# A change to a kernel

A Trainium2 kernel in raw Bass. Each change is traced through the code before it is run; then its result is given, and at the end why.

## The inputs

From the reference program:

~~~python
D_MODEL = 1024
BATCH = 1
SEQ = 512
DEPTH = 2
CHUNK = 64
Q_BLOCK = 128
N_MEM = 256
MAX_STREAM_OFFSET = 4096
LN_EPS = 1e-5
RMS_EPS = 1e-6
DA_HEAD_DIM = 64
DA_V_DIM = 2 * DA_HEAD_DIM
DA_WIDTH = D_MODEL // 2
DA_HEADS = DA_WIDTH // DA_V_DIM
DA_QK = 2 * DA_HEADS * DA_HEAD_DIM
ROPE_THETA = 10000.0
RW_HEAD_DIM = 64
RW_WIDTH = D_MODEL // 4
RW_HEADS = RW_WIDTH // RW_HEAD_DIM
RW_DECAY_RANK = 32
RW_AAA_RANK = 32
RW_GATE_RANK = 64
RW_IN = 3 * RW_WIDTH + RW_DECAY_RANK + RW_AAA_RANK + RW_GATE_RANK
RW_SPLITS = tuple(int(v) for v in np.cumsum([RW_WIDTH, RW_WIDTH, RW_WIDTH, RW_DECAY_RANK, RW_AAA_RANK]))
RW_DECAY_SCALE = math.exp(-0.5)
RW_LNX_EPS = 64e-5
S5_WIDTH = D_MODEL - DA_WIDTH - RW_WIDTH
S5_GROUP_CH = 16
S5_GROUPS = S5_WIDTH // S5_GROUP_CH
S5_STATE = 64
MIX_WIDTH = DA_WIDTH + RW_WIDTH + S5_WIDTH
IN_SIZES = (DA_QK, DA_QK, DA_WIDTH, RW_IN, S5_WIDTH)
IN_WIDTH = sum(IN_SIZES)
IN_SPLITS = tuple(int(v) for v in np.cumsum(IN_SIZES)[:-1])
~~~

The reference program's inputs, by name, type and shape:

~~~text
x: float32 [1, 512, 1024]
mem: float32 [1, 256, 1024]
positions: int32 [1, 512]
w_in: float32 [2, 1024, 2688]
da_lam_q1: float32 [2, 64]
da_lam_k1: float32 [2, 64]
da_lam_q2: float32 [2, 64]
da_lam_k2: float32 [2, 64]
da_subln_g: float32 [2, 128]
rw_mu: float32 [2, 896]
rw_w0: float32 [2, 256]
rw_w2: float32 [2, 32, 256]
rw_a0: float32 [2, 256]
rw_a2: float32 [2, 32, 256]
rw_g2: float32 [2, 64, 256]
rw_k_k: float32 [2, 256]
rw_k_a: float32 [2, 256]
rw_r_k: float32 [2, 4, 64]
rw_lnx_g: float32 [2, 256]
rw_lnx_b: float32 [2, 256]
s5_a_re: float32 [2, 16, 64]
s5_a_im: float32 [2, 16, 64]
s5_b_re: float32 [2, 16, 64, 16]
s5_b_im: float32 [2, 16, 64, 16]
s5_c_re: float32 [2, 16, 16, 64]
s5_c_im: float32 [2, 16, 16, 64]
s5_d: float32 [2, 256]
s5_log_step: float32 [2, 16]
s5_glu_w: float32 [2, 256, 256]
s5_glu_b: float32 [2, 256]
s5_out_g: float32 [2, 256]
w_out: float32 [2, 1024, 1024]
ln1_g: float32 [2, 1024]
ln1_b: float32 [2, 1024]
ca_wq: float32 [2, 1024, 1024]
ca_wkv: float32 [2, 1024, 2048]
ca_wo: float32 [2, 1024, 1024]
ln2_g: float32 [2, 1024]
ln2_b: float32 [2, 1024]
ffn_w_up: float32 [2, 1024, 5632]
ffn_conv_w: float32 [2, 3, 2816]
ffn_conv_b: float32 [2, 2816]
ffn_w_down: float32 [2, 2816, 1024]
ln3_g: float32 [2, 1024]
ln3_b: float32 [2, 1024]
~~~

## The kernel

This version passes the check below. Parts that the changes do not touch are left out, as marked.

~~~python
import math
from contextlib import ExitStack
import numpy as np
import concourse.bass as bass
from concourse import mybir
DEPTH, D, T = 2, 1024, 512
P = 128
KT, NT = D // P, T // P
DA_HEADS, DA_W = 4, 512
RW_W, RW_IN, RW_TILES = 256, 896, 7
S5_W, S5_GROUPS, S5_STATE, S5_CH = 256, 16, 64, 16
S5_TILES = S5_GROUPS * S5_STATE // P
IN_W = 3 * DA_W + RW_IN + S5_W
N_MEM, MT, MEM_HEADS = 256, 2, 4
D_FF = 2816
FT = D_FF // P
CH = 64
# ... lines 18 to 25 left out
TWO_PI_SAFE = 6.283184
# ... lines 27 to 30 left out
C_EYE = 8 * P
C_S5M = C_EYE + CH
# ... lines 33 to 38 left out
C_W = C_SC + len(SC)
LEVELS = [2, 4, 8, 16, 32]
S1 = {}
S2 = {}
# ... lines 43 to 91 left out
def build(nc, io):
# ... lines 93 to 95 left out
    with ctx:
# ... lines 97 to 99 left out
        xT = sb("xT", [P, KT, T])
# ... lines 101 to 103 left out
        ropeC, ropeS = sb("ropeC", [P, T]), sb("ropeS", [P, T])
        K = sb("consts", [P, C_W])
        lev = sb("level_masks", [P, len(LEVELS), 2, P])
        lnrow = sb("lnrow", [P, 2, D])
        col1, col2, col3 = sb("col1", [P, S1_N]), sb("col2", [P, S2_N]), sb("col3", [P, 24])
        stat = sb("stat", [P, 2, 40])
        lamc = sb("lamc", [P, 4])
        s5c = sb("s5c", [P, 24, S5_TILES])
        arena = sb("arena", [P, 24448])
        def view(at, *shape):
            n = int(np.prod(shape))
            assert at + n <= 24448, (at, n)
            v = arena[:, at:at + n]
            if len(shape) == 2:
                v = v.rearrange("p (a b) -> p a b", b=shape[1])
            if len(shape) == 3:
                v = v.rearrange("p (a b c) -> p a b c", b=shape[1], c=shape[2])
            return v
        qT, kT, vtok = view(0, 4, T), view(2048, 4, T), view(4096, NT, DA_W)
        PR = view(6144, RW_TILES, T + 2)
        uT = view(9744, 2, T)
        lrw = view(10768, RW_W)
        bn = view(11024, 2, S5_TILES, S5_CH)
        cn = view(11280, 2, 2, P)
        WK = 11792
        gluw = view(WK, 2, S5_W)
        AP_ = view(WK + 512, 4, T)
        aT = view(WK + 2560, 4, T)
        oh, osq, orr = view(WK + 4608, T), view(WK + 5120, T), view(WK + 5632, T)
# ... lines 133 to 144 stand in the diff
        rP = view(R + 7680, NCH, CH + 1)
        vT_, bT_, kT_ = (view(R + 8200 + 512 * i, NT, P) for i in range(3))
        zA = view(R + 9736, 2, NT * P)
        uw = view(R + 10760, 2, NT * P)
        rZ = view(R + 512 * 7, 2, NT * P)
        rH, rS, rG, rQ = rw["K"], rw["iP"], rw["Bh"], rw["Kh"]
        rY = uT[:, 0, :]
        assert R + 11784 <= 24448
# ... lines 153 to 163 left out
        def const(name):
            i = C_SC + list(SC).index(name)
            return K[:, i:i + 1]
        ident, ones, bones, rot = (K[:, c:c + P] for c in (C_ID, C_ONE, C_BONE, C_ROT))
# ... lines 168 to 173 left out
        S = {}
# ... lines 175 to 192 left out
        def raises(name):
            S[name].n += 1
            return S[name].h, 1
        def latest(name):
            return S[name].h, S[name].n
        def bank(g):
            return banks[groups[g][0]]
        def fills(g):
            return S[f"bank{groups[g][0]}_filled"].h, 1
        def filled(g):
            return S[f"bank{groups[g][0]}_filled"].h, groups[g][1] + 1
        def empties(g):
            return S[f"bank{groups[g][0]}_emptied"].h, 1
        def emptied(g):
            return S[f"bank{groups[g][0]}_emptied"].h, groups[g][1] + 1
        def free_for(g):
            return S[f"bank{groups[g][0]}_emptied"].h, groups[g][1]
        def chan(w, c0, n=256):
            return ("chan", w, c0, n)
# ... lines 212 to 218 stand in the diff
        chunks += [chan("ca_wq", 256 * i) for i in range(4)]
        chunks += [chan("ca_wkv", 256 * i) for i in range(4)]
        chunks += [tok("ca_wkv", 4 * i, 4, D + 512 * h) for h in range(2) for i in range(2)]
        chunks += [tok("ca_wo", 4 * i, 4, 512 * h) for h in range(2) for i in range(2)]
        for i in range(FT // 2):
            chunks += [chan("ffn_w_up", 256 * i), chan("ffn_w_up", D_FF + 256 * i)]
        chunks += [tok("ffn_w_down", 4 * i, min(4, FT - 4 * i), 0) for i in range(6)]
        def slot(c):
            v = ring[:, c % RING, :]
            kind = chunks[c]
# ... lines 229 to 242 left out
            with eng.Fori(0, DEPTH) as l:
                new_segment()
                body(l)
                rest()
        @block.tensor
# ... lines 248 to 257 stand in the diff
                return banks[b]
            mm = nc.tensor.matmul
            def next_chunk():
                c = state["chunk"]
                state["chunk"] += 1
                return c, slot(c)
            def loaded(c):
                return S[f"slot{c % RING}_loaded"].h, 16 * (c // RING + 1)
            def used_with_group(c, g):
                used[c] = filled(g)
            def used_with_step(c):
                one = raises("chunk_used")
                used[c] = latest("chunk_used")
                return one
            def transposes(g, srcs):
                ps = take_bank(g)
                pe.wait_ge(*free_for(g))
                for i, s in enumerate(srcs):
                    ins = nc.tensor.transpose(ps[:, i * P:(i + 1) * P], s, ident)
                ins.then_inc(*fills(g))
            def to_channels(tag, t):
# ... lines 279 to 284 stand in the diff
                    pe.wait_ge(*loaded(c))
                    for j in range(chunks[c][3] // P):
                        g = names.pop(0)
                        ps = take_bank(g)
                        pe.wait_ge(*free_for(g))
# ... lines 290 to 296 stand in the diff
                        g = f"{tag}{t}{h}"
                        ps = take_bank(g)
                        pe.wait_ge(*free_for(g))
                        for k in range(KT):
                            ins = mm(ps[:, :], lhs[:, k, t * P:(t + 1) * P], weights(h, k), start=k == 0, stop=k == KT - 1)
                        ins.then_inc(*fills(g))
                return g
            def four_chunks(tag, lhs):
                cs = [next_chunk() for _ in range(4)]
                for c, _ in cs:
                    pe.wait_ge(*loaded(c))
                g = project_tokens_resident(tag, lhs, lambda h, k: cs[2 * h + k // 4][1][:, k % 4, :])
                for c, _ in cs:
                    used_with_group(c, g)
            def prologue():
                fresh()
                pe.wait_ge(S["small_loaded"].h, 16 * 6)
# ... lines 314 to 346 stand in the diff
                    pe.wait_ge(*free_for(f"glu{n}"))
# ... lines 348 to 359 stand in the diff
                    h, i = todo[n]
                    for s in range(2):
                        g = f"sc{h}{i}{s}"
                        ps = take_bank(g)
                        pe.wait_ge(*free_for(g))
                        r = slice(64 * s, 64 * s + 64)
                        mm(ps[:, 0:(i + 1) * P], qT[r, h, i * P:(i + 1) * P], kT[r, h, 0:(i + 1) * P], start=True, stop=False)
                        ins = mm(ps[:, i * P + 64:(i + 1) * P], K[0:1, C_MROW:C_MROW + P], K[0:1, C_NEG:C_NEG + CH],
                                 start=False, stop=True)
                        ins.then_inc(*fills(g))
                def weights(n):
# ... lines 371 to 373 left out
                    if i == NT - 1:
# ... lines 375 to 377 left out
                        pe.wait_ge(*free_for(f"o{h}"))
                        for b in range(NT):
                            ins = mm(ps[:, b * P:T], vtok[:, b, h * P:(h + 1) * P], aT[:, b, b * P:T], start=b == 0, stop=b == NT - 1)
                        ins.then_inc(*fills(f"o{h}"))
                def norm(h):
                    pe.wait_ge(*emptied(f"o{h}"))
                    ps = take_bank(f"oss{h}")
                    pe.wait_ge(*free_for(f"oss{h}"))
                    mm(ps[:, :], ones, osq, start=True, stop=True).then_inc(*fills(f"oss{h}"))
# ... lines 387 to 539 left out
            def cross():
# ... lines 541 to 549 left out
                def weights(n):
# ... lines 551 to 553 left out
                    if i == NT - 1:
                        for ii in range(NT):
                            pe.wait_ge(*emptied(f"pT{h}{ii}"))
                        for d in range(2):
                            g = f"co{h}{d}"
                            ps = take_bank(g)
                            pe.wait_ge(*free_for(g))
                            for m in range(MT):
                                ins = mm(ps[:, :], mV[:, m, (2 * h + d) * P:(2 * h + d + 1) * P], pT2[:, m, :], start=m == 0, stop=m == 1)
                            ins.then_inc(*fills(g))
# ... lines 564 to 568 left out
            def body(l):
# ... lines 570 to 573 left out
                for i, n in enumerate((S1_N, S2_N, 24)):
                    ps = take_bank(f"sheet{i}")
                    pe.wait_ge(*free_for(f"sheet{i}"))
                    nc.tensor.transpose(ps[:, 0:n], sheet[0:n, i, :], ident[0:n, 0:n]).then_inc(*fills(f"sheet{i}"))
                ps = take_bank("cT")
                pe.wait_ge(*free_for("cT"))
                for i in range(2):
                    for ct in range(2):
                        ins = nc.tensor.transpose(ps[:, (2 * i + ct) * P:(2 * i + ct + 1) * P], cn[:, i, ct, :], ident)
                ins.then_inc(*fills("cT"))
                pe.wait_ge(S["lam_row"].h, 1)
                ps = take_bank("lam")
                pe.wait_ge(*free_for("lam"))
                mm(ps[:, 0:2], ones[0:1, :], lamr[0:1, 4, 0:2], start=True, stop=True).then_inc(*fills("lam"))
                for t in range(NT):
                    for h in range(2):
# ... lines 590 to 625 stand in the diff
                attention()
                for j in range(2):
                    rwkv(j)
                pe.wait_ge(S["hT_s5"].h, 2)
# ... lines 630 to 640 left out
                for h in range(2):
                    vs = [take_bank(f"mv{m}{h}") for m in range(MT)]
                    for m in range(MT):
                        pe.wait_ge(*free_for(f"mv{m}{h}"))
                    for half in range(2):
                        c, w = next_chunk()
                        pe.wait_ge(*loaded(c))
                        for m in range(MT):
                            for k in range(4):
                                kk = 4 * half + k
                                ins = mm(vs[m][:, :], memT[:, kk, m * P:(m + 1) * P], w[:, k, :], start=kk == 0, stop=kk == KT - 1)
                            if half:
                                ins.then_inc(*fills(f"mv{m}{h}"))
# ... lines 654 to 683 left out
                for i in range(6):
                    c, w = next_chunk()
                    pe.wait_ge(*loaded(c))
                    for t in range(NT):
                        for k in range(chunks[c][3]):
                            kk = 4 * i + k
# ... lines 690 to 707 left out
        def _(sp):
# ... lines 709 to 727 left out
            with sp.Fori(0, DEPTH) as l:
                new_segment()
                def layer_chunk(c):
                    kind = chunks[c]
# ... lines 732 to 773 left out
        def _(act):
# ... lines 775 to 789 left out
            def body(l):
# ... lines 791 to 795 left out
                def copy_out(g, dst, n=T):
                    act.wait_ge(*filled(g))
                    ps = bank(g)
                    A(dst, ps[:, 0:n], ACT.Copy).then_inc(*empties(g))
                    act.wait_ge(*emptied(g))
                def channels_out(tag, t):
                    for h in range(2):
# ... lines 803 to 805 left out
                        A(xT[:, 4 * h:4 * h + 4, t * P:(t + 1) * P], ps[:, :].rearrange("p (k t) -> p k t", k=4), ACT.Copy).then_inc(*empties(g))
                        act.wait_ge(*emptied(g))
                def layer_norm(n, t):
                    act.wait_ge(S["ln_var"].h, NT * n + t + 1)
                    v = stat[:, t % 2, 1:2]
                    A(v, v, ACT.Ln, bias=const("ln_eps")).then_inc(*raises("act_step"))
                    act.wait_ge(*latest("act_step"))
                    A(v, v, ACT.Exp, scale=-0.5).then_inc(*raises("ln_rstd"))
# ... lines 814 to 821 left out
                A(s5c[:, 0, :], col3[:, 0:8], ACT.Exp).then_inc(*raises("s5_col_a"))
                act.wait_ge(*latest("s5_col_a"))
                act.wait_ge(S["s5_col_v"].h, 2)
                A(s5c[:, 3, :], s5c[:, 1, :], ACT.Exp).then_inc(*raises("s5_col_a"))
                act.wait_ge(*latest("s5_col_a"))
                A(s5c[:, 8, :], s5c[:, 5, :], ACT.Sin).then_inc(*raises("act_step"))
                act.wait_ge(*latest("act_step"))
                A(s5c[:, 9, :], s5c[:, 5, :], ACT.Abs).then_inc(*raises("act_step"))
                act.wait_ge(*latest("act_step"))
                A(s5c[:, 9, :], s5c[:, 9, :], ACT.Sin, bias=const("half_pi"), scale=-1.0).then_inc(*raises("s5_col_a"))
                act.wait_ge(*latest("s5_col_a"))
                act.wait_ge(*filled("cT"))
                ps = bank("cT")
                A(cT[:, 0:2, :], ps[:, 0:2 * P].rearrange("p (a b) -> p a b", a=2), ACT.Copy).then_inc(*raises("act_step"))
# ... lines 836 to 867 stand in the diff
                    A(s_r[:, n, :], ps[:, :], ACT.Sigmoid, bias=col2[:, S2["s5_glu_b"][0] + n:S2["s5_glu_b"][0] + n + 1]).then_inc(*empties(f"glu{n}"))
                    act.wait_ge(*emptied(f"glu{n}"))
# ... lines 870 to 875 stand in the diff
                act.wait_ge(*latest("act_step"))
                A(yT[:, 1, :], yT[:, 0, :], ACT.Exp, scale=-0.5).then_inc(*empties("s5ss"))
                act.wait_ge(*emptied("s5ss"))
                def attn_head_out(h):
# ... lines 880 to 883 left out
                    A(oh, ps[:, :], ACT.Copy).then_inc(*raises("act_step"))
                    act.wait_ge(*latest("act_step"))
                    A(osq, ps[:, :], ACT.Square).then_inc(*empties(f"o{h}"))
                    act.wait_ge(*emptied(f"o{h}"))
                def attn_head_norm(h):
                    act.wait_ge(*filled(f"oss{h}"))
                    ps = bank(f"oss{h}")
                    A(orr, ps[:, :], ACT.Ln, bias=const("rms_eps"), scale=1.0 / P).then_inc(*empties(f"oss{h}"))
                    act.wait_ge(*emptied(f"oss{h}"))
                    A(orr, orr, ACT.Exp, scale=-0.5).then_inc(*raises("attn_rs"))
                    act.wait_ge(*latest("attn_rs"))
                def attn_weights_out(n):
# ... lines 896 to 901 left out
                    A(aT[:, 0:i + 1, i * P:(i + 1) * P], ps[:, 0:(i + 1) * P].rearrange("p (a b) -> p a b", a=i + 1), ACT.Copy).then_inc(*empties(g))
                    act.wait_ge(*emptied(g))
                for n in range(DA_HEADS * NT + 1):
                    h, i = n // NT, n % NT
                    if n < DA_HEADS * NT:
                        for s in range(2):
# ... lines 908 to 913 left out
                            A(AP_[:, 2 * (n % 2) + s, 0:(i + 1) * P], ps[:, 0:(i + 1) * P], ACT.Exp,
                                   bias=stat[:, n % 2, 4 + s:5 + s], scale=0.125, accum_out=stat[:, n % 2, 6 + s:7 + s]).then_inc(*empties(g))
# ... lines 916 to 1065 left out
        def _(dve):
            V = nc.vector
            tt, ts, stt = V.tensor_tensor, V.tensor_scalar, V.scalar_tensor_tensor
            mult, add, sub = ALU.mult, ALU.add, ALU.subtract
# ... lines 1070 to 1085 left out
                V.tensor_copy(posf, posr.bitcast(i32)).then_inc(*raises("dve_step"))
# ... lines 1087 to 1090 left out
            def body(l):
# ... lines 1092 to 1142 left out
                rho, sn, cs = s[3], s[8], s[9]
                tt(s[10], rho, cs, mult).then_inc(*raises("dve_step"))
                dve.wait_ge(*latest("dve_step"))
                ts(s[10], s[10], -1.0, None, add).then_inc(*raises("dve_step"))
# ... lines 1147 to 1153 left out
                tt(s[12], s[12], s[13], add).then_inc(*raises("dve_step"))
                dve.wait_ge(*latest("dve_step"))
                V.reciprocal(s[12], s[12]).then_inc(*raises("dve_step"))
# ... lines 1157 to 1161 left out
                tt(s[13], s[13], s[14], add).then_inc(*raises("dve_step"))
# ... lines 1163 to 1168 left out
                dve.wait_ge(*latest("dve_step"))
                tt(s[14], s[14], s[15], sub).then_inc(*raises("dve_step"))
                dve.wait_ge(*latest("dve_step"))
                tt(s[14], s[14], s[12], mult).then_inc(*raises("dve_step"))
                dve.wait_ge(*latest("dve_step"))
# ... lines 1174 to 1270 stand in the diff
                    tt(zT[:, n, :], zT[:, n, :], s_r[:, n, :], mult).then_inc(*raises("s5_g"))
                    dve.wait_ge(*latest("s5_g"))
                dve.wait_ge(*emptied("s5ss"))
                dve.wait_ge(*filled(f"v{NT - 1}"))
                for ct in range(2):
                    g0 = S2["s5_out_g"][0] + ct
                    stt(hT[:, 6 + ct, :], zT[:, ct, :], col2[:, g0:g0 + 1], yT[:, 1, :], mult, mult).then_inc(*raises("hT_s5"))
                    dve.wait_ge(*latest("hT_s5"))
                def head_out(h):
                    dve.wait_ge(S["attn_rs"].h, h + 1)
                    stt(hT[:, h, :], oh, lamc[:, 2:3], orr, mult, mult).then_inc(*raises("hT_da"))
                    dve.wait_ge(*latest("hT_da"))
                for n in range(DA_HEADS * NT):
# ... lines 1284 to 1286 left out
                    for b in range(2):
                        dve.wait_ge(*filled(f"sc{h}{i}{b}"))
                        ps = bank(f"sc{h}{i}{b}")
                        V.reduce_max(st[:, 8 + b:9 + b], ps[:, 0:w], AX.X).then_inc(*raises("dve_step"))
                        dve.wait_ge(*latest("dve_step"))
                        ts(st[:, 4 + b:5 + b], st[:, 8 + b:9 + b], -0.125, None, mult).then_inc(*raises("attn_max"))
# ... lines 1293 to 1295 left out
                    V.reciprocal(st[:, 6:8], st[:, 6:8]).then_inc(*raises("dve_step"))
# ... lines 1297 to 1325 left out
                        V.tensor_tensor_scan(rP[:, c, 1:], t0[:, c * CH:(c + 1) * CH], zero, 1.0, mult, add).then_inc(*raises("dve_step"))
# ... lines 1327 to 1479 left out
                for i in range(FT):
# ... lines 1481 to 1484 left out
                    ts(fc, a[:, 2:T + 2], w(2), col1[:, 3 * FT + i:3 * FT + i + 1], mult, add).then_inc(*raises("dve_step"))
                    dve.wait_ge(*latest("dve_step"))
                    stt(fc, a[:, 1:T + 1], w(1), fc, mult, add).then_inc(*raises("dve_step"))
                    dve.wait_ge(*latest("dve_step"))
                    stt(fc, a[:, 0:T], w(0), fc, mult, add).then_inc(*raises("ffn_c"))
# ... lines 1490 to 1495 left out
                for t in range(NT):
# ... lines 1497 to 1499 left out
                    stt(xx, xx, ALPHA, ps[:, :], mult, add).then_inc(*empties(f"dn{t}0"))
# ... lines 1501 to 1505 left out
        def _(pool):
            G = nc.gpsimd
            def prologue():
                pass
            def body(l):
# ... lines 1511 to 1529 stand in the diff
                    for t in range(NT):
                        pool.wait_ge(S["ln_hat"].h, NT * n + t + 1)
                        G.tensor_tensor(x[:, t, :], x[:, t, :], lnrow[:, 0, :], ALU.mult).then_inc(*raises("pool_step"))
                        pool.wait_ge(*latest("pool_step"))
                        G.tensor_tensor(x[:, t, :], x[:, t, :], lnrow[:, 1, :], ALU.add).then_inc(*raises("ln_out"))
# ... lines 1535 to 1556 left out
~~~

## The check

Each version is built for the chip and then run in the instruction-level simulator with its race detector on. The run must end, and the outputs must be finite and agree with the reference within bounds. A version can fail by a data race, a semaphore race, a deadlock, NaN or inf, wrong values, a read of memory that it has not written, or a refusal by the build. The simulator fills memory that was never written with NaN and refuses most reads of bytes that still belong to an earlier tile.

## Change 1, to the kernel above

~~~diff
--- before.py
+++ after.py
@@ -133,12 +133,17 @@
         S = WK + 6144
         cT = view(S, 4, P)
         bpad, bT, cpad = view(S + 512, 2, P), view(S + 768, 2, P), view(S + 1024, 2, P)
-        s_c, s_s = view(S + 1280, T), view(S + 1792, T)
+        s_cos = [view(S + 1280, T), view(S + 5376, T)]
+        s_sin = [view(S + 1792, T), view(S + 5888, T)]
         s_m = [view(S + 2304 + 512 * i, T) for i in range(4)]
         s_z = [view(S + 4352 + 512 * i, T) for i in range(2)]
-        s_x = [view(S + 5376 + 512 * i, T) for i in range(2)]
         assert S + 6400 <= 24448
+        s_turn, s_round = view(WK + 512, T), view(WK + 1024, T)
+        rope_a, rope_b = view(WK + 1536, T), view(WK + 2048, T)
+        s_n = [view(WK + 2560 + 512 * i, T) for i in range(4)]
         yT, zT, s_r = view(WK + 4608, 2, T), view(WK + 2560, 2, T), view(WK + 512, 2, T)
+        shifted = view(WK + 5632, T)
+        b_parts = view(WK + 5632, 4, S5_CH)
         R = WK + 512
         rw = {n: view(R + 512 * i, T) for i, n in enumerate(
             ["LR", "a", "g", "t0", "iP", "kk", "kmod", "A", "B", "Bh", "K", "Kh", "R", "bonus", "t1"])}
@@ -212,7 +217,7 @@
         def tok(w, k0, nk, n0):
             return ("tok", w, k0, nk, n0)
         RW0 = 3 * DA_W
-        chunks = [chan("w_in", RW0 + 256 * i) for i in range(4)] + [chan("w_in", RW0 + 1024, 128)]
+        chunks = [chan("w_in", RW0 + RW_IN)] + [chan("w_in", RW0 + 256 * i) for i in range(3)] + [chan("w_in", RW0 + 768, 128)]
         chunks += [chan("w_in", 256 * i) for i in range(4)]
         chunks += [tok("w_in", 4 * i, 4, 2 * DA_W) for i in range(2)]
         chunks += [tok("w_out", 4 * i, 4, 512 * h) for h in range(2) for i in range(2)]
@@ -248,10 +253,14 @@
         def _(pe):
             state = {}
             def fresh():
-                state.update(rot=0, long=0, uses=[0] * 8, chunk=0)
-            def take_bank(g, long=False):
-                b = 6 + state["long"] % 2 if long else state["rot"] % 6
-                state["long" if long else "rot"] += 1
+                state.update(uses=[0] * 8, chunk=0)
+                share_banks(turn=[0, 1, 2, 3, 4, 5, 6, 7])
+            def share_banks(**pools):
+                state["pools"] = pools
+            def take_bank(g, kind="turn"):
+                pool = state["pools"][kind]
+                b = pool.pop(0)
+                pool.append(b)
                 assert g not in groups, g
                 groups[g] = (b, state["uses"][b])
                 state["uses"][b] += 1
@@ -279,6 +288,9 @@
                 for h in range(2):
                     transposes(f"{tag}{t}{h}", [x[:, t, (4 * h + i) * P:(4 * h + i + 1) * P] for i in range(4)])
             def project_channels(names, rhs, n=T):
+                for _ in projection_steps(names, rhs, n):
+                    pass
+            def projection_steps(names, rhs, n=T):
                 names = list(names)
                 while names:
                     c, w = next_chunk()
@@ -290,7 +302,9 @@
                         for k in range(KT):
                             ins = mm(ps[:, 0:n], w[:, k, j * P:(j + 1) * P], rhs[:, k, :], start=k == 0, stop=k == KT - 1)
                         ins.then_inc(*fills(g))
-                    used_with_group(c, g)
+                        if j == chunks[c][3] // P - 1:
+                            used_with_group(c, g)
+                        yield g
             def project_tokens_resident(tag, lhs, weights):
                 for t in range(NT):
                     for h in range(2):
@@ -314,33 +328,33 @@
                 for m in range(MT):
                     for h in range(2):
                         transposes(f"mem{m}{h}", [memtok[:, m, (4 * h + i) * P:(4 * h + i + 1) * P] for i in range(4)])
-            def s5_main(j):
-                ct, jj = j // 4, j % 4
+            def s5_inputs_T(j):
                 pe.wait_ge(S["s5_b"].h, j + 1)
                 ps = take_bank(f"bT{j}")
                 pe.wait_ge(*free_for(f"bT{j}"))
                 for i in range(2):
                     ins = nc.tensor.transpose(ps[:, i * P:(i + 1) * P], bpad[:, i, :], ident)
                 ins.then_inc(*fills(f"bT{j}"))
+            def s5_inputs(j):
                 pe.wait_ge(*emptied(f"bT{j}"))
                 for i in range(2):
-                    ps = take_bank(f"bu{j}{i}")
+                    ps = take_bank(f"bu{j}{i}", "s5_in")
                     pe.wait_ge(*free_for(f"bu{j}{i}"))
-                    mm(ps[:, :], bT[:, i, :], uT[:, ct, :], start=True, stop=True).then_inc(*fills(f"bu{j}{i}"))
+                    mm(ps[:, :], bT[:, i, :], uT[:, j // 4, :], start=True, stop=True).then_inc(*fills(f"bu{j}{i}"))
             def s5_out(j):
                 ct, jj = j // 4, j % 4
                 if jj == 0:
-                    state["y"] = take_bank(f"y{ct}", long=True)
+                    state["y"] = take_bank(f"y{ct}", "s5_y")
                     pe.wait_ge(*free_for(f"y{ct}"))
                 pe.wait_ge(S["s5_x"].h, 2 * (j + 1))
                 pe.wait_ge(S["s5_c"].h, j + 1)
                 for i in range(2):
-                    ins = mm(state["y"][:, :], cpad[:, i, :], s_x[i], start=jj == 0 and i == 0, stop=jj == 3 and i == 1)
+                    ins = mm(state["y"][:, :], cpad[:, i, :], s_n[2 * i], start=jj == 0 and i == 0, stop=jj == 3 and i == 1)
                 if jj == 3:
                     ins.then_inc(*fills(f"y{ct}"))
                 else:
                     ins.then_inc(S["s5_y"].h, 1)
-            def s5_tail():
+            def s5_gate():
                 pe.wait_ge(S["s5_z"].h, 2)
                 for n in range(2):
                     ps = take_bank(f"glu{n}")
@@ -348,12 +362,41 @@
                     for k in range(2):
                         ins = mm(ps[:, :], gluw[:, k, n * P:(n + 1) * P], zT[:, k, :], start=k == 0, stop=k == 1)
                     ins.then_inc(*fills(f"glu{n}"))
+            def s5_norm():
                 pe.wait_ge(S["s5_sq"].h, 1)
                 ps = take_bank("s5ss")
                 pe.wait_ge(*free_for("s5ss"))
                 for k in range(2):
                     ins = mm(ps[:, :], ones, s_r[:, k, :], start=k == 0, stop=k == 1)
                 ins.then_inc(*fills("s5ss"))
+            def mixer_projections():
+                for _ in projection_steps([f"rw{i}" for i in range(RW_TILES)], xT):
+                    yield
+                for i, nm in enumerate(projection_steps([f"q{i}" for i in range(4)] + [f"k{i}" for i in range(4)], xT)):
+                    if i:
+                        rotate(i - 1)
+                    yield
+                cs = [next_chunk() for _ in range(2)]
+                for c, _ in cs:
+                    pe.wait_ge(*loaded(c))
+                for t in range(NT):
+                    g = f"v{t}"
+                    ps = take_bank(g)
+                    pe.wait_ge(*free_for(g))
+                    for k in range(KT):
+                        ins = mm(ps[:, :], xT[:, k, t * P:(t + 1) * P], cs[k // 4][1][:, k % 4, :], start=k == 0, stop=k == KT - 1)
+                    ins.then_inc(*fills(g))
+                    if t == 0:
+                        rotate(7)
+                    if t == NT - 1:
+                        for c, _ in cs:
+                            used_with_group(c, g)
+                    yield
+            def rotate(i):
+                pe.wait_ge(*emptied(f"{'qk'[i // 4]}{i % 4}"))
+                ps = take_bank(f"rot{i}", "rot")
+                pe.wait_ge(*free_for(f"rot{i}"))
+                mm(ps[:, :], rot, (qT if i < 4 else kT)[:, i % 4, :], start=True, stop=True).then_inc(*fills(f"rot{i}"))
             def attention():
                 todo = [(h, i) for h in range(DA_HEADS) for i in range(NT)]
                 def scores(n):
@@ -590,36 +633,30 @@
                         pe.wait_ge(*emptied(f"x0{t}{h}"))
                 for nm in ("sheet0", "sheet1", "sheet2", "lam"):
                     pe.wait_ge(*emptied(nm))
-                project_channels([f"rw{i}" for i in range(RW_TILES)] + ["u0", "u1"], xT)
-                project_channels([f"q{i}" for i in range(4)] + [f"k{i}" for i in range(4)], xT)
-                for i in range(8):
-                    nm = f"{'qk'[i // 4]}{i % 4}"
-                    pe.wait_ge(*emptied(nm))
-                    ps = take_bank(f"rot{i}")
-                    pe.wait_ge(*free_for(f"rot{i}"))
-                    mm(ps[:, :], rot, (qT if i < 4 else kT)[:, i % 4, :], start=True, stop=True).then_inc(*fills(f"rot{i}"))
-                vs = [take_bank(f"v{t}") for t in range(NT)]
-                for t in range(NT):
-                    pe.wait_ge(*free_for(f"v{t}"))
-                for half in range(2):
-                    c, w = next_chunk()
-                    pe.wait_ge(*loaded(c))
-                    for t in range(NT):
-                        for k in range(4):
-                            kk = 4 * half + k
-                            ins = mm(vs[t][:, :], xT[:, kk, t * P:(t + 1) * P], w[:, k, :], start=kk == 0, stop=kk == KT - 1)
-                        if half:
-                            ins.then_inc(*fills(f"v{t}"))
-                    if half:
-                        used_with_group(c, f"v{NT - 1}")
-                    else:
-                        ins.then_inc(*used_with_step(c))
+                share_banks(turn=[0, 1, 2], rot=[3, 7], s5_in=[4, 5], s5_y=[6])
+                project_channels(["u0", "u1"], xT)
+                steps = mixer_projections()
                 pe.wait_ge(*emptied("u0"))
                 pe.wait_ge(*emptied("u1"))
+                s5_inputs_T(0)
+                next(steps)
+                s5_inputs(0)
                 for j in range(S5_TILES):
-                    s5_main(j)
-                    s5_out(j)
-                s5_tail()
+                    next(steps)
+                    if j + 1 < S5_TILES:
+                        s5_inputs_T(j + 1)
+                    if j:
+                        s5_out(j - 1)
+                    next(steps)
+                    if j + 1 < S5_TILES:
+                        s5_inputs(j + 1)
+                s5_out(S5_TILES - 1)
+                next(steps)
+                s5_gate()
+                next(steps)
+                s5_norm()
+                assert next(steps, "done") == "done"
+                share_banks(turn=[0, 1, 2, 3, 4, 5, 6, 7])
                 for t in range(NT):
                     pe.wait_ge(*emptied(f"v{t}"))
                 pe.wait_ge(S["rope_done"].h, 8)
@@ -836,32 +873,42 @@
                 act.wait_ge(*latest("act_step"))
                 A(cT[:, 2:4, :], ps[:, 2 * P:].rearrange("p (a b) -> p a b", a=2), ACT.Copy, scale=-1.0).then_inc(*empties("cT"))
                 act.wait_ge(*emptied("cT"))
-                for i in range(RW_TILES):
-                    copy_out(f"rw{i}", PR[:, i, 2:T + 2])
+                def s5_tables(j):
+                    act.wait_ge(S["s5_tables"].h, j + 1)
+                    if j >= 2:
+                        act.wait_ge(S["s5_n"].h, 4 * (j - 1))
+                    A(s_sin[j % 2], s_turn, ACT.Sin, scale=TWO_PI_SAFE).then_inc(*raises("act_step"))
+                    act.wait_ge(*latest("act_step"))
+                    A(s_round, s_turn, ACT.Abs).then_inc(*raises("act_step"))
+                    act.wait_ge(*latest("act_step"))
+                    A(s_cos[j % 2], s_round, ACT.Sin, bias=const("half_pi"), scale=-TWO_PI_SAFE).then_inc(*raises("s5_col_a"))
+                    act.wait_ge(*latest("s5_col_a"))
+                def s5_inputs_T(j):
+                    act.wait_ge(*filled(f"bT{j}"))
+                    ps = bank(f"bT{j}")
+                    if j:
+                        act.wait_ge(*filled(f"bu{j - 1}1"))
+                    A(bT, ps[:, 0:2 * P].rearrange("p (a b) -> p a b", a=2), ACT.Copy).then_inc(*empties(f"bT{j}"))
+                    act.wait_ge(*emptied(f"bT{j}"))
                 copy_out("u0", uT[:, 0, :])
                 copy_out("u1", uT[:, 1, :])
-                for i in range(8):
-                    copy_out(f"{'qk'[i // 4]}{i % 4}", (qT if i < 4 else kT)[:, i % 4, :])
-                for t in range(NT):
-                    copy_out(f"v{t}", vtok[:, t, :])
+                results = [(f"rw{i}", PR[:, i, 2:T + 2]) for i in range(RW_TILES)]
+                results += [(f"q{i}", qT[:, i, :]) for i in range(4)] + [(f"k{i}", kT[:, i, :]) for i in range(4)]
+                results += [(f"v{t}", vtok[:, t, :]) for t in range(NT)]
+                s5_tables(0)
+                s5_inputs_T(0)
+                copy_out(*results[0])
                 for j in range(S5_TILES):
-                    act.wait_ge(S["s5_tables"].h, j + 1)
-                    if j:
-                        act.wait_ge(S["s5_n"].h, 4 * j)
-                    A(s_s, s_z[0], ACT.Sin, scale=TWO_PI_SAFE).then_inc(*raises("act_step"))
-                    act.wait_ge(*latest("act_step"))
-                    A(s_z[1], s_z[0], ACT.Abs).then_inc(*raises("act_step"))
-                    act.wait_ge(*latest("act_step"))
-                    A(s_c, s_z[1], ACT.Sin, bias=const("half_pi"), scale=-TWO_PI_SAFE).then_inc(*raises("s5_col_a"))
-                    act.wait_ge(*latest("s5_col_a"))
-                    act.wait_ge(*filled(f"bT{j}"))
-                    ps = bank(f"bT{j}")
-                    A(bT, ps[:, 0:2 * P].rearrange("p (a b) -> p a b", a=2), ACT.Copy).then_inc(*empties(f"bT{j}"))
-                    act.wait_ge(*emptied(f"bT{j}"))
+                    copy_out(*results[2 * j + 1])
+                    if j + 1 < S5_TILES:
+                        s5_tables(j + 1)
+                        s5_inputs_T(j + 1)
+                    copy_out(*results[2 * j + 2])
                 for ct in range(2):
                     act.wait_ge(*emptied(f"y{ct}"))
                     A(zT[:, ct, :], yT[:, ct, :], ACT.Gelu_apprx_tanh).then_inc(*raises("s5_z"))
                     act.wait_ge(*latest("s5_z"))
+                copy_out(*results[-2])
                 for n in range(2):
                     act.wait_ge(*filled(f"glu{n}"))
                     ps = bank(f"glu{n}")
@@ -870,6 +917,7 @@
                 act.wait_ge(S["s5_g"].h, 2)
                 A(s_r, zT, ACT.Square).then_inc(*raises("s5_sq"))
                 act.wait_ge(*latest("s5_sq"))
+                copy_out(*results[-1])
                 act.wait_ge(*filled("s5ss"))
                 ps = bank("s5ss")
                 A(yT[:, 0, :], ps[:, :], ACT.Ln, bias=const("rms_eps"), scale=1.0 / S5_W).then_inc(*raises("act_step"))
@@ -1174,97 +1222,112 @@
                 dve.wait_ge(*emptied("cT"))
                 V.memset(PR[:, :, 0:2], 0.0).then_inc(*raises("dve_step"))
                 dve.wait_ge(*latest("dve_step"))
-                for i in range(RW_TILES):
+                def token_shift(i):
                     dve.wait_ge(*emptied(f"rw{i}"))
-                    tt(s_m[0], PR[:, i, 1:T + 1], PR[:, i, 2:T + 2], sub).then_inc(*raises("dve_step"))
-                    dve.wait_ge(*latest("dve_step"))
-                    stt(PR[:, i, 2:T + 2], s_m[0], col2[:, i:i + 1], PR[:, i, 2:T + 2], mult, add).then_inc(*raises("shift_done"))
+                    tt(shifted, PR[:, i, 1:T + 1], PR[:, i, 2:T + 2], sub).then_inc(*raises("dve_step"))
+                    dve.wait_ge(*latest("dve_step"))
+                    stt(PR[:, i, 2:T + 2], shifted, col2[:, i:i + 1], PR[:, i, 2:T + 2], mult, add).then_inc(*raises("shift_done"))
                     dve.wait_ge(*latest("shift_done"))
-                for i in range(8):
+                def rotary(i):
                     raw = (qT if i < 4 else kT)[:, i % 4, :]
                     dve.wait_ge(*filled(f"rot{i}"))
                     ps = bank(f"rot{i}")
-                    tt(s_m[1], ps[:, :], ropeS[:, :], mult).then_inc(*empties(f"rot{i}"))
+                    tt(rope_a, ps[:, :], ropeS[:, :], mult).then_inc(*empties(f"rot{i}"))
                     dve.wait_ge(*emptied(f"rot{i}"))
-                    tt(s_m[2], raw, ropeC[:, :], mult).then_inc(*raises("dve_step"))
-                    dve.wait_ge(*latest("dve_step"))
-                    tt(raw, s_m[1], s_m[2], add).then_inc(*raises("rope_done"))
+                    tt(rope_b, raw, ropeC[:, :], mult).then_inc(*raises("dve_step"))
+                    dve.wait_ge(*latest("dve_step"))
+                    tt(raw, rope_a, rope_b, add).then_inc(*raises("rope_done"))
                     dve.wait_ge(*latest("rope_done"))
                 iota = K[:, C_IOTA:C_IOTA + T]
-                for j in range(S5_TILES):
-                    ct, jj = j // 4, j % 4
-                    def c(i):
-                        return s5c[:, i, j:j + 1]
-                    mask = K[:, C_S5M + jj * P:C_S5M + (jj + 1) * P]
-                    q, m = s_z[0], s_z[1]
-                    ts(q, iota, c(7), None, mult).then_inc(*raises("dve_step"))
+                def s5_mask(j):
+                    return K[:, C_S5M + j % 4 * P:C_S5M + (j % 4 + 1) * P]
+                def s5_turns(j):
+                    q, m = s_turn, s_round
+                    ts(q, iota, s5c[:, 7, j:j + 1], None, mult).then_inc(*raises("dve_step"))
                     dve.wait_ge(*latest("dve_step"))
                     ts(m, q, ROUND, ROUND, add, sub).then_inc(*raises("dve_step"))
                     dve.wait_ge(*latest("dve_step"))
                     tt(q, q, m, sub).then_inc(*raises("dve_step"))
                     dve.wait_ge(*latest("dve_step"))
-                    stt(q, iota, c(6), q, mult, add).then_inc(*raises("dve_step"))
+                    stt(q, iota, s5c[:, 6, j:j + 1], q, mult, add).then_inc(*raises("dve_step"))
                     dve.wait_ge(*latest("dve_step"))
                     ts(m, q, ROUND, ROUND, add, sub).then_inc(*raises("dve_step"))
                     dve.wait_ge(*latest("dve_step"))
                     tt(q, q, m, sub).then_inc(*raises("s5_tables"))
                     dve.wait_ge(*latest("s5_tables"))
+                def s5_padded_b(j):
+                    gr, gi = s5c[:, 13, j:j + 1], s5c[:, 14, j:j + 1]
+                    br, bi = bn[:, 0, j, :], bn[:, 1, j, :]
+                    ts(b_parts[:, 0, :], bi, gi, None, mult).then_inc(*raises("dve_step"))
+                    dve.wait_ge(*latest("dve_step"))
+                    ts(b_parts[:, 1, :], bi, gr, None, mult).then_inc(*raises("dve_step"))
+                    dve.wait_ge(*latest("dve_step"))
+                    stt(b_parts[:, 2, :], br, gr, b_parts[:, 0, :], mult, sub).then_inc(*raises("dve_step"))
+                    dve.wait_ge(*latest("dve_step"))
+                    stt(b_parts[:, 3, :], br, gi, b_parts[:, 1, :], mult, add).then_inc(*raises("dve_step"))
+                    dve.wait_ge(*latest("dve_step"))
                     if j:
-                        dve.wait_ge(S["s5_x"].h, 2 * j)
-                    br, bi = bn[:, 0, j, :], bn[:, 1, j, :]
-                    b4 = s_m[0][:, 0:64].rearrange("p (a b) -> p a b", b=16)
-                    ts(b4[:, 0, :], bi, c(14), None, mult).then_inc(*raises("dve_step"))
-                    dve.wait_ge(*latest("dve_step"))
-                    ts(b4[:, 1, :], bi, c(13), None, mult).then_inc(*raises("dve_step"))
-                    dve.wait_ge(*latest("dve_step"))
-                    stt(b4[:, 2, :], br, c(13), b4[:, 0, :], mult, sub).then_inc(*raises("dve_step"))
-                    dve.wait_ge(*latest("dve_step"))
-                    stt(b4[:, 3, :], br, c(14), b4[:, 1, :], mult, add).then_inc(*raises("dve_step"))
-                    dve.wait_ge(*latest("dve_step"))
-                    if j:
-                        dve.wait_ge(*emptied(f"bT{j - 1}"))
+                        dve.wait_ge(*filled(f"bT{j - 1}"))
                     for i in range(2):
-                        tt(bpad[:, i, :].rearrange("p (g h) -> p g h", h=16), b4[:, 2 + i, :].unsqueeze(1).to_broadcast([P, 8, 16]),
-                                mask.rearrange("p (g h) -> p g h", h=16), mult).then_inc(*raises("s5_b" if i else "dve_step"))
+                        tt(bpad[:, i, :].rearrange("p (g h) -> p g h", h=16), b_parts[:, 2 + i, :].unsqueeze(1).to_broadcast([P, 8, 16]),
+                                s5_mask(j).rearrange("p (g h) -> p g h", h=16), mult).then_inc(*raises("s5_b" if i else "dve_step"))
                         dve.wait_ge(*latest("s5_b" if i else "dve_step"))
-                    if j:
-                        if jj == 0:
-                            dve.wait_ge(*filled(f"y{ct - 1}"))
-                        else:
-                            dve.wait_ge(S["s5_y"].h, j - ct)
-                    for i in range(2):
-                        tt(cpad[:, i, :], cT[:, 2 * i + ct, :], mask, mult).then_inc(*raises("s5_c" if i else "dve_step"))
-                        dve.wait_ge(*latest("s5_c" if i else "dve_step"))
+                def s5_skip(ct):
+                    dve.wait_ge(*filled(f"y{ct}"))
+                    ps = bank(f"y{ct}")
+                    stt(yT[:, ct, :], uT[:, ct, :], col2[:, S2["s5_d"][0] + ct:S2["s5_d"][0] + ct + 1], ps[:, :], mult, add).then_inc(*empties(f"y{ct}"))
+                    dve.wait_ge(*emptied(f"y{ct}"))
+                s5_turns(0)
+                s5_padded_b(0)
+                for j in range(S5_TILES):
+                    ct = j // 4
+                    cos, sin = s_cos[j % 2], s_sin[j % 2]
                     dve.wait_ge(S["s5_col_a"].h, 4 + j)
                     dve.wait_ge(*filled(f"bu{j}0"))
                     pr = bank(f"bu{j}0")
                     dve.wait_ge(*filled(f"bu{j}1"))
                     pi = bank(f"bu{j}1")
-                    tt(s_m[0], pr[:, :], s_c, mult).then_inc(*raises("dve_step"))
-                    dve.wait_ge(*latest("dve_step"))
-                    tt(s_m[1], pi[:, :], s_s, mult).then_inc(*raises("dve_step"))
-                    dve.wait_ge(*latest("dve_step"))
-                    tt(s_m[2], pi[:, :], s_c, mult).then_inc(*empties(f"bu{j}1"))
+                    tt(s_m[0], pr[:, :], cos, mult).then_inc(*raises("dve_step"))
+                    dve.wait_ge(*latest("dve_step"))
+                    tt(s_m[1], pi[:, :], sin, mult).then_inc(*raises("dve_step"))
+                    dve.wait_ge(*latest("dve_step"))
+                    tt(s_m[2], pi[:, :], cos, mult).then_inc(*empties(f"bu{j}1"))
                     dve.wait_ge(*emptied(f"bu{j}1"))
-                    tt(s_m[3], pr[:, :], s_s, mult).then_inc(*empties(f"bu{j}0"))
+                    tt(s_m[3], pr[:, :], sin, mult).then_inc(*empties(f"bu{j}0"))
                     dve.wait_ge(*emptied(f"bu{j}0"))
+                    if j + 1 < S5_TILES:
+                        s5_turns(j + 1)
+                        s5_padded_b(j + 1)
+                    for i in range(2 * j, min(2 * j + 2, RW_TILES)):
+                        token_shift(i)
+                    if j >= 4:
+                        rotary(2 * j - 8)
+                        if j < 7:
+                            rotary(2 * j - 7)
                     dve.wait_ge(S["s5_w"].h, 2 * j + 2)
                     for i in range(2):
-                        V.tensor_tensor_scan(s_z[i], c(3).to_broadcast([P, T]), s_x[i], 0.0, mult, add).then_inc(*raises("dve_step"))
+                        V.tensor_tensor_scan(s_z[i], s5c[:, 3, j:j + 1].to_broadcast([P, T]), s_m[2 * i], 0.0, mult, add).then_inc(*raises("dve_step"))
                         dve.wait_ge(*latest("dve_step"))
-                    tt(s_m[0], s_z[0], s_c, mult).then_inc(*raises("s5_n"))
+                    if j:
+                        if j % 4 == 0:
+                            dve.wait_ge(*filled(f"y{ct - 1}"))
+                        else:
+                            dve.wait_ge(S["s5_y"].h, j - ct)
+                    tt(s_n[0], s_z[0], cos, mult).then_inc(*raises("s5_n"))
                     dve.wait_ge(*latest("s5_n"))
-                    tt(s_m[1], s_z[1], s_s, mult).then_inc(*raises("s5_n"))
+                    tt(s_n[1], s_z[1], sin, mult).then_inc(*raises("s5_n"))
                     dve.wait_ge(*latest("s5_n"))
-                    tt(s_m[2], s_z[0], s_s, mult).then_inc(*raises("s5_n"))
+                    tt(s_n[2], s_z[0], sin, mult).then_inc(*raises("s5_n"))
                     dve.wait_ge(*latest("s5_n"))
-                    tt(s_m[3], s_z[1], s_c, mult).then_inc(*raises("s5_n"))
+                    tt(s_n[3], s_z[1], cos, mult).then_inc(*raises("s5_n"))
                     dve.wait_ge(*latest("s5_n"))
-                    if jj == 3:
-                        dve.wait_ge(*filled(f"y{ct}"))
-                        ps = bank(f"y{ct}")
-                        stt(yT[:, ct, :], uT[:, ct, :], col2[:, S2["s5_d"][0] + ct:S2["s5_d"][0] + ct + 1], ps[:, :], mult, add).then_inc(*empties(f"y{ct}"))
-                        dve.wait_ge(*emptied(f"y{ct}"))
+                    for i in range(2):
+                        tt(cpad[:, i, :], cT[:, 2 * i + ct, :], s5_mask(j), mult).then_inc(*raises("s5_c" if i else "dve_step"))
+                        dve.wait_ge(*latest("s5_c" if i else "dve_step"))
+                    if j == 4:
+                        s5_skip(0)
+                rotary(7)
+                s5_skip(1)
                 dve.wait_ge(*filled("glu1"))
                 for n in range(2):
                     dve.wait_ge(*emptied(f"glu{n}"))
@@ -1511,19 +1574,14 @@
                 for j in range(S5_TILES):
                     pool.wait_ge(*emptied(f"bu{j}1"))
                     pool.wait_ge(*emptied(f"bu{j}0"))
-                    if j:
-                        if j % 4 == 0:
-                            pool.wait_ge(*filled(f"y{j // 4 - 1}"))
-                        else:
-                            pool.wait_ge(S["s5_y"].h, j - j // 4)
-                    G.tensor_tensor(s_x[0], s_m[0], s_m[1], ALU.add).then_inc(*raises("s5_w"))
+                    G.tensor_tensor(s_m[0], s_m[0], s_m[1], ALU.add).then_inc(*raises("s5_w"))
                     pool.wait_ge(*latest("s5_w"))
-                    G.tensor_tensor(s_x[1], s_m[2], s_m[3], ALU.subtract).then_inc(*raises("s5_w"))
+                    G.tensor_tensor(s_m[2], s_m[2], s_m[3], ALU.subtract).then_inc(*raises("s5_w"))
                     pool.wait_ge(*latest("s5_w"))
                     pool.wait_ge(S["s5_n"].h, 4 * j + 4)
-                    G.tensor_tensor(s_x[0], s_m[0], s_m[1], ALU.subtract).then_inc(*raises("s5_x"))
+                    G.tensor_tensor(s_n[0], s_n[0], s_n[1], ALU.subtract).then_inc(*raises("s5_x"))
                     pool.wait_ge(*latest("s5_x"))
-                    G.tensor_tensor(s_x[1], s_m[2], s_m[3], ALU.add).then_inc(*raises("s5_x"))
+                    G.tensor_tensor(s_n[2], s_n[2], s_n[3], ALU.add).then_inc(*raises("s5_x"))
                     pool.wait_ge(*latest("s5_x"))
                 for n in range(3):
                     pool.wait_ge(S["rows_loaded"].h, 32 * (n + 1))
~~~

### Trace

1. Hunks in order.
- Views: `s_cos`/`s_sin` become pairs, `s_x` goes, and `s_turn`, `s_round`, `rope_a`, `rope_b`, `s_n`, `shifted` and `b_parts` appear under WK.
- `chunks`: the u chunk moves first.
- `take_bank`: pools replace rot/long.
- `projection_steps` becomes a generator.
- PE S5: `s5_inputs_T`, `s5_inputs`, `s5_out`, `s5_gate`, `s5_norm`, `mixer_projections` and `rotate`.
- PE body: interleaved, with pools turn [0,1,2], rot [3,7], s5_in [4,5], s5_y [6].
- ACT: tables and bT copies run one iteration ahead, between 19 copies.
- DVE: token shift and rotary move inside the j loop.
- Pool: works in place on `s_m` and `s_n`, and its s5_y wait is gone.

2. Space. Relative to WK:
- `gluw` 0..512, `s_turn` 512..1024, `s_round` 1024..1536, `rope_a` 1536..2048, `rope_b` 2048..2560.
- `s_n` 2560..4608, `yT` 4608..5632, `shifted`/`b_parts` 5632..6144.
- S starts at 6144.

Relative to S, `s_m` is 2304..4352, `s_z` 4352..5376, `s_cos[1]` 5376..5888 and `s_sin[1]` 5888..6400. The end is 17936+6400=24336 floats, under 24448. The only overlaps are `s_r` on `s_turn`+`s_round`, `zT` on `s_n[0:2]`, and `b_parts` on `shifted`.

3. Chunks. u sits at RW0+896 with 256 columns. The rw chunks start at RW0+0, 256, 512 and 768 (128 wide), which is 896 columns in 7 tiles. `projection_steps` pops 2+2+2+1 names, so five chunks remain and later indices do not shift. v uses chunks 9 and 10, and `used_with_group` records both at t=3. `four_chunks` already holds four slots, so two at once fit.

4. Yield count. There are 7 rw, 8 qk and 4 v steps, 19 in all. `next` runs once, then 16 times in the loop, then twice. The final `next(steps, "done")` then returns "done". ACT copies results[0], then [1]..[16], then [-2]=17 and [-1]=18. The order matches.

5. Banks in the turn pool.
- u0 takes 0, u1 takes 1, bT0 takes 2, rw0 takes 0.
- For j=0, rw1 takes 1, bT1 takes 2, rw2 takes 0. This repeats through j=6.
- For j=7, v0 takes 1 and v1 takes 2 (bT7 emptied by ACT in its j=6).
- Then v2 takes 0, glu0 1, glu1 2, v3 0 and s5ss 1.

Each PE fill printed in this phase waits on `free_for`. Emptied increments on one bank, from ACT or DVE, are therefore separated by a PE fill. No mixed-increment wait appears.

6. Could the first trips deadlock? DVE runs `s5_turns(0)` and `s5_padded_b(0)`, giving s5_tables=1 and s5_b=1. PE fills bT0 and ACT copies it after `s5_tables(0)`, which raises s5_col_a to 4. PE fills rw0, then bu00 and bu01 in banks 4 and 5. DVE j=0 waits for col_a 4 and both bu groups. It empties them, issues turns(1) and padded_b(1), giving s5_b=2, then shifts rw0 and rw1. PE reaches rw1 before its s5_b≥2 wait, so neither side blocks. ACT copies rw1 before `s5_tables(1)`.

7. Middle trip j=4.
- PE step 9 (q2) also issues rot1, which waits for q1 emptied (ACT j=3) and bank 7.
- T(5) wants s5_b≥6, raised by DVE before `rotary(0)`.
- `s5_out(3)` wants s5_x≥8, raised by Pool j=3, and fills y0.
- Step 10 issues rot2 in bank 3 after rot0 is emptied by DVE `rotary(0)`.
- DVE `rotary(1)` needs only rot1, already issued. It then waits for s5_w≥10 and filled y0, both reachable.
- `s5_skip(0)` empties y0, so `s5_out(4)` in PE j=5 can open y1 in bank 6.

8. Last trip. DVE j=7 runs `rotary(6)`; rot6 came in PE j=6. It then waits for s5_y≥7-1=6. The increments come from outs 0, 1, 2, 4, 5 and 6, exactly 6, and out 6 sits in PE j=7 after v0 and rot7. rot7 waits for k3 emptied by ACT j=6 and for rot5 emptied by DVE j=6. `s5_out(7)` wants s5_x≥16 and s5_c≥8. DVE then does `rotary(7)` and `s5_skip(1)`. ACT copies v0 and v1 and applies Gelu; PE has v2 out before `s5_gate`. v3 is filled before PE's s5_sq wait, and ACT copies v3 only after raising s5_sq. The chain ends.

9. Table buffers. Does ACT overwrite `s_cos[j%2]` in use? Its wait for s5_n≥4*(j-1) covers iteration j-2: for j=2, s5_n≥4 means all four products of iteration 0. `s_turn`/`s_round` for j+1 are rewritten by DVE after s5_col_a≥4+j, when ACT's reads and its Abs write have completed.

10. `bpad`, `bT` and `cpad`. DVE waits for filled bT{j-1} before rewriting `bpad`, and PE's increment rides on its last transpose. ACT waits for filled bu{j-1}1 before rewriting `bT`. The Trainium skill's TensorE page states that matmuls complete in program order, so bu{j-1}0 is covered too. `cpad` is rewritten after s5_y≥j-ct, or after filled y0 at j=4.

11. The Pool's removed wait covered `s_x`. Is in-place `s_m[0]` safe? Pool waits for bu{j}0 emptied, DVE's last product. Scans run after s5_w≥2j+2, so Pool has finished reading `s_m[1]` and `s_m[3]` before DVE's next products. DVE writes `s_n` only after its s5_y/filled wait, so PE no longer reads `s_n[0]` or `s_n[2]`, and through s5_x Pool has finished with `s_n[1]` and `s_n[3]`. Pool writes `s_n[0]` after s5_n≥4j+4. PE reads `s_n[2 * i]`, namely 0 and 2, which carry z0·cos−z1·sin and z0·sin+z1·cos.

12. Arithmetic and operands. `gi`=14 and `gr`=13 give the old four parts. `j % 4 * P` is (j%4)·128. Every DVE product has at most one PSUM input, and Pool touches SBUF only. `shifted` and `b_parts` are both DVE-only with a wait after each op.

13. End aliases. Gelu into `zT` follows emptied y1, which follows PE's read of `s_n`, itself after Pool's s5_x 16. Sigmoid into `s_r` comes after the last tables. `AP_` over `rope_a`/`rope_b` is written after attn_max, which DVE raises after `rotary(7)`. RWKV views come later, with PE having waited for rope_done≥8.

14. Bank rotation elsewhere. Eight banks in turn ask `free_for` of an older group than six did, which loosens printed waits. Calls in the omitted PE parts are not visible. The placement of `sheet`, `lamr` and other omitted names is not printed either, so whether they lie under `s_turn` cannot be checked.

15. Forecast. Every printed handoff closes. The riskiest new access is the in-place `s_n` reuse between DVE, Pool and PE, closed by `dve.wait_ge(S["s5_y"].h, j - ct)` and filled y0. The remaining risk is in omitted views. The version is expected to pass.

Verdict before the run: it passes the check (chance of passing: 86 in 100).

### Result

The version failed with a data race.

~~~text
RaceCondition: Single-core race (core 0)
WRITE(arena) without proper synchronization with prior op READ(arena) which is PE instruction #263, but this WRITE is only synchronized with PE instructions through #262.
Prior Instruction I-460 :  PE Matmult wait:S[s5_c]>=8 out=[dt.float32@bank6_set:[[512, 128], [1, 512]]] in=[dt.float32@arena_set+14352:[[24448, 128], [1, 512]], dt.float32@arena_set+18960:[[24448, 128], [1, 128]]] start_tensor_calc=False stop_tensor_calc=False tile_size=(128, 128) tile_position=(0, 0) 
Current Instruction I-3522 : ACT Activation wait:S[bank6_emptied]>=2 out=[dt.float32@arena_set+14352:[[24448, 128], [1, 512]]] in=[dt.float32@arena_set+16400:[[24448, 128], [1, 512]], 0, 1, 0] func=ActivationFunctionType.Gelu_apprx_tanh  update:S[s5_z]++1
~~~

## Trying a fix

The refused write is ACT's `Gelu_apprx_tanh` at arena offset 14352, which is WK 11792 + 2560: both `zT[:, 0, :]` and `s_n[0]`. Its input 16400 is `yT[:, 0, :]`, so this is ct=0. The prior read of 14352 is PE #263, with S[s5_c]>=8: the first matmul of `s5_out(7)`.

Step 13 credits the Gelu with a wait for emptied y1, but `act.wait_ge(*emptied(f"y{ct}"))` at ct=0 waits only for y0, emptied by `s5_skip(0)` in DVE's j=4. ACT's preceding copy of v1 proves PE only up to v1, which PE issues just before `s5_out(7)`. Placing `s_n` over `zT` set this off.

Both Gelus need PE's last read of `s_n`. Emptied y1 supplies it: DVE empties y1 after `s5_out(7)` fills it. Moving `s_n` would need space; `s_r` and `AP_` show no like slip.

~~~diff
--- before.py
+++ after.py
@@ -906,5 +906,5 @@
                     copy_out(*results[2 * j + 2])
                 for ct in range(2):
-                    act.wait_ge(*emptied(f"y{ct}"))
+                    act.wait_ge(*emptied("y1"))
                     A(zT[:, ct, :], yT[:, ct, :], ACT.Gelu_apprx_tanh).then_inc(*raises("s5_z"))
                     act.wait_ge(*latest("s5_z"))
~~~

Emptied y1 follows filled y1, PE's last matmul of `s5_out(7)`, and through s5_x Pool's last reads of `s_n`. It also follows `s5_skip(0)`, so y0's data is covered. No deadlock is added: PE issues `s5_out(7)` before v2 and `s5_gate`, and DVE's `rotary(7)` needs nothing further from ACT. Counts and space are unchanged. Left-out views in the attention and RWKV phases, reached only after this point, are the remaining risk. Chance of passing: 88 in 100.

The patched version passed the check.

The passing run confirms the cause; the patched version was not run on a chip. The patch cures the fault but adds more order than needed: for the first Gelu filled y1 would do, and that Gelu now also waits for `s5_skip(1)`. The try's "Both Gelus need PE's last read of `s_n`" is false of the shared bytes: the second overwrites `s_n[1]`, which Pool reads, not PE; it follows PE only through its input `yT[:, 1, :]`. Its forecast guesses at left-out views.

## Why change 1 failed

Bytes shared by two views need an ordered handoff from the old view's last access to them to the new view's first write of them; the message and the Trainium skill's architecture page, on engines synchronised only by semaphores, support this. Before the change `s_x` and `s_m` lay clear of `zT`.

A chip can be harmed (not run): Gelu values could replace `s_n[0]` before PE reads it, or late S5 writes could spoil `zT`.

The trace in hindsight. Step 13 went wrong: "Gelu into `zT` follows emptied y1" holds only for `ct=1`. Step 7 had already placed `s5_skip(0)` in trip j=4, and step 2 had listed `zT` over `s_n[0:2]`. Joining the two would have shown that the wait at `ct=0` does not order the write against trip 7's use of `s_n[0]`.

Step 2 was also false in saying "The only overlaps": `AP_` covers `s_turn` to `rope_b`, `aT` covers all of `s_n`, and `oh`, `osq` and `orr` cover `yT` and `shifted`. Step 13 itself names one of these. Step 11 traced the `s_n` handoffs among DVE, Pool and PE but omitted ACT as a writer through `zT`.

Step 15 is therefore false where it says "Every printed handoff closes" and where it leaves the remaining risk to omitted views: the open handoff was in printed code, and the patched version closed it there.

To carry over. When a change moves working buffers under an existing view, check for each loop index, the first included, what orders each write through that view after the new tenant's last reads and writes of the same bytes, and what orders the tenant's first writes after the view's last accesses to them.
